# A change to a kernel

A Trainium2 kernel in raw Bass. Each change is traced through the code before it is run; then its result is given, and at the end why.

## The inputs

From the reference program:

~~~python
D_MODEL = 2048
BATCH = 1
SEQ = 512
DEPTH = 1
DEC_BATCH = 8
DEC_SEQ = 4
PAST_LEN = 4096
PAGE_SIZE = 128
N_MEM = 256
POOL_WIDTH = D_MODEL // 2
CONV_WIDTH = D_MODEL - POOL_WIDTH
POOL_WINDOWS = (2, 4, 8, 16)
N_POOL_GROUPS = len(POOL_WINDOWS)
POOL_GC = POOL_WIDTH // N_POOL_GROUPS
POOL_BUF = max(POOL_WINDOWS) - 1
CONV_K = 3
CONV_BUF = CONV_K - 1
N_CONV_HEADS = 8
IN_COLS = POOL_WIDTH + 3 * CONV_WIDTH
N_XHEADS = 4
XHEAD_DIM = D_MODEL // N_XHEADS
D_FF = 4 * D_MODEL
EPS = 1e-6
kernel_name = "hymba_pool_conv_memxattn_step"
_drawn_inputs = setup_inputs
def setup_inputs(seed: int = 0) -> dict:
    key = jax.random.key(seed)
    ks = jax.random.split(key, 24)
    f = jnp.float32
    n = lambda k, shape, s: jax.random.normal(k, shape, f) * s
    return {
        "x_prompt": n(ks[0], (BATCH, SEQ, D_MODEL), 1.0),
        "x_sample": n(ks[1], (DEC_BATCH, DEC_SEQ, D_MODEL), 1.0),
        "mem_prompt": n(ks[2], (BATCH, N_MEM, D_MODEL), 1.0),
        "cache_mem_k": n(ks[3], (DEPTH, DEC_BATCH, N_MEM, N_XHEADS, XHEAD_DIM), 1.0),
        "cache_mem_v": n(ks[4], (DEPTH, DEC_BATCH, N_MEM, N_XHEADS, XHEAD_DIM), 1.0),
        "state_pool": n(ks[5], (DEPTH, DEC_BATCH, POOL_BUF, POOL_WIDTH), 1.0),
        "state_conv": n(ks[6], (DEPTH, DEC_BATCH, CONV_BUF, CONV_WIDTH), 1.0),
        "norm_mix": 1.0 + n(ks[7], (DEPTH, D_MODEL), 0.05),
        "w_in": n(ks[8], (DEPTH, D_MODEL, IN_COLS), D_MODEL ** -0.5),
        "w_pool": n(ks[9], (DEPTH, N_POOL_GROUPS, POOL_GC, POOL_GC), POOL_GC ** -0.5),
        "pool_scale": 1.0 + n(ks[10], (DEPTH, POOL_WIDTH), 0.05),
        "conv_w": n(ks[11], (DEPTH, CONV_K, CONV_WIDTH), CONV_K ** -0.5),
        "w_out": n(ks[12], (DEPTH, D_MODEL, D_MODEL), D_MODEL ** -0.5),
        "norm_attn": 1.0 + n(ks[13], (DEPTH, D_MODEL), 0.05),
        "norm_mem": 1.0 + n(ks[14], (DEPTH, D_MODEL), 0.05),
        "w_q": n(ks[15], (DEPTH, D_MODEL, D_MODEL), D_MODEL ** -0.5),
        "w_k": n(ks[16], (DEPTH, D_MODEL, D_MODEL), D_MODEL ** -0.5),
        "w_v": n(ks[17], (DEPTH, D_MODEL, D_MODEL), D_MODEL ** -0.5),
        "w_o": n(ks[18], (DEPTH, D_MODEL, D_MODEL), D_MODEL ** -0.5),
        "norm_mlp": 1.0 + n(ks[19], (DEPTH, D_MODEL), 0.05),
        "w_up": n(ks[20], (DEPTH, D_MODEL, D_FF), D_MODEL ** -0.5),
        "w_down": n(ks[21], (DEPTH, D_FF, D_MODEL), D_FF ** -0.5),
        "norm_final": 1.0 + n(ks[22], (D_MODEL,), 0.05),
    }
def setup_inputs(seed=0):
    import zlib
    import numpy as np
    out = dict(_drawn_inputs(seed))
    spreads = {}
    factors = {'norm_attn': 8.0}
    for name, (base, spread) in spreads.items():
        noise = np.random.default_rng([zlib.crc32(name.encode()), seed]).standard_normal(out[name].shape)
        drawn = base * np.exp(spread * noise) if base else spread * noise
        out[name] = __import__('jax').numpy.asarray(drawn.astype(out[name].dtype))
    for name, factor in factors.items():
        out[name] = (out[name] * factor).astype(out[name].dtype)
    return out
~~~

## The kernel

This version passes the check below. Parts that the changes do not touch are left out, as marked.

~~~python
import concourse.bass as bass
from concourse import mybir
from contextlib import ExitStack, contextmanager
F32 = mybir.dt.float32
F32R = mybir.dt.float32r
ACT = mybir.ActivationFunctionType
ALU = mybir.AluOpType
AX = mybir.AxisListType
ds = bass.ds
P = 128
D = 2048
KT = D // P
SEQ, NB, DEC = 512, 8, 4
SAMPLE = NB * DEC
TOK = SEQ + SAMPLE
HALF = TOK // 2
CH = 8
MEM = 256
HEADS, HT = 4, 4
HD = HT * P
# ... lines 21 to 23 left out
POOL_LINE = PAD + SEQ + NB * (PAD + DEC)
# ... lines 25 to 32 left out
G_MIX, G_ATTN, G_MEM, G_MLP, G_FINAL = (KT * n for n in range(5))
POOL_SCALE = 5 * KT
CONV_W = POOL_SCALE + CH
ONES = CONV_W + 3 * CH
IDENT = ONES + P
INV = IDENT + P
# ... lines 39 to 45 stand in the diff
    ("pool_map", 2,  8,  8, 0,  0,  0,  0),
    ("pool_out", 16, 16, 0, 0,  0,  0,  0),
    ("conv_in", 48, 24,  8, 8,  8,  0,  0),
    ("conv_out", 16, 16, 16, 0, 0, 16, 16),
    ("q_proj",  32, 16,  0, 0,  0,  0,  0),
    ("attend_0", 0,  0, 10, 0,  8,  0,  0),
# ... lines 52 to 61 left out
def starts():
    at, out = dict.fromkeys(COUNTS, 0), {}
    for name, *adds in PHASES:
        out[name] = dict(at)
        for key, add in zip(COUNTS, adds):
            at[key] += add
# ... lines 68 to 72 left out
TURNS = 12
# ... lines 74 to 77 left out
class Steps:
    def __init__(self, eng, sem):
        self.eng, self.sem, self.base, self.n = eng, sem, 0, 0
    def did(self, ins):
        ins.then_inc(self.sem, 1)
# ... lines 83 to 85 left out
    def then(self, ins):
        self.did(ins)
        self.settle()
    @contextmanager
    def loop(self, first, last, each):
        before = self.base + self.n
        with self.eng.Fori(first, last) as i:
# ... lines 93 to 96 left out
def build(nc, weights, x_t, mem_t, params, cache_k, cache_v, pool_state, conv_state,
          y_t, k_t, v_out, pool_new, conv_new):
    ctx = ExitStack()
    with ctx:
# ... lines 101 to 106 left out
        a_at = room(KT * 2 * TOK * 4)
        b_at = room(CH * 2 * TOK * 4)
        A = at("inner_a", [P, KT, 2, TOK], F32R, a_at)
        B = at("inner_b", [P, CH, 2, TOK], F32R, b_at)
        MEMS = at("mem_split", [P, KT, 2, MEM], F32R, b_at)
        Q = at("queries", [P, KT, TOK], F32, b_at)
        a_half = a_at + CH * 2 * TOK * 4
        MEM_RAW = at("mem_raw", [P, KT, MEM], F32, a_half)
        Y = at("y_out", [P, KT, TOK], F32, a_at)
        X = at("residual", [P, KT, TOK], F32, room(KT * TOK * 4))
# ... lines 117 to 119 left out
        PAR = at("par", [P, PARAMS], F32, room(PARAMS * 4))
        RSTD = at("rstd", [P, TOK], F32, room(TOK * 4))
        SUMS = at("square_sums", [P, TOK], F32, room(TOK * 4))
        RSTDM = at("rstd_mem", [P, MEM + 2], F32, room((MEM + 2) * 4))
        t_at = room(5 * POOL_LINE * 4)
        TA, TB, TC, TD, TE = (at(f"temp_{n}", [P, POOL_LINE], F32, t_at + n * POOL_LINE * 4) for n in range(5))
# ... lines 126 to 133 left out
        KV = at("kv_heads", [P, 2, UNIT], F32, a_half)
        CACHE_A = at("cache_ring_a", [P, 2, GROUPS, 512], F32, a_half + 8192)
        PT = at("probs_turned", [P, 2, SEQ], F32, a_half + 24576)
        PS = at("sample_probs_turned", [P, 2, 2, P], F32, a_half + 28672)
        OS = at("sample_out", [P, 2, HD], F32, a_half + 30720)
        CACHE_T = at("cache_ring_t", [P, 2, GROUPS, 512], F32, t_at)
        PROBS = at("probs", [P, 12, MEM], F32, t_at)
        KEYS = at("keys_even", [P, UNIT], F32, t_at + 12288)
        assert cnew_at - t_at >= 16384 and CH * 2 * TOK * 4 >= 34816
        M = ctx.enter_context(nc.psum_tensor("psum_main", [P, 4, 512], F32))
        S = ctx.enter_context(nc.psum_tensor("psum_side", [P, 4, 512], F32))
        def sem(name):
            return ctx.enter_context(nc.semaphore(name))
# ... lines 147 to 149 left out
        units_used = sem("units_used")
# ... lines 151 to 156 left out
        squared = sem("squared")
        summed = sem("summed")
        sums_done = sem("sums_done")
        warm = sem("warm")
        var_ready = sem("var_ready")
        root_ready = sem("root_ready")
        y_ready = sem("y_ready")
# ... lines 164 to 170 stand in the diff
        pool_loaded = [sem(f"pool_loaded_{n}") for n in range(2)]
        pool_kept = sem("pool_kept")
        pool_stored = [sem(f"pool_stored_{n}") for n in range(2)]
        group_done = sem("group_done")
        conv_loaded = sem("conv_loaded")
# ... lines 176 to 184 left out
        probs_ready = sem("probs_ready")
        turned = sem("turned")
        turned_out = sem("turned_out")
# ... lines 188 to 193 left out
        def pool_map_out(c):
            return (M, S)[c // 2 % 2][:, 2 * (c % 2):2 * (c % 2) + 2, 0:HALF]
        def turned_at(item):
            return item % 2
        def cache_ring(n):
            return (CACHE_T if n < 2 * SETS else CACHE_A)[:, n % 2]
        def unit(name, extra, n):
            u = START[name]["units"] + n
            return extra + u // RING, u % RING
# ... lines 203 to 207 left out
        def _(sp):
# ... lines 209 to 212 left out
            for n, (k0, k1) in enumerate(MEM_PIECES):
                sp.dma_start(MEM_RAW[:, k0:k1, :], mem_v[:, k0:k1, :]).then_inc(mem_loaded[n], 16)
                if n != 1:
                    load(0, max(0, n - 1))
            with sp.Fori(1, UNITS // RING) as turn:
# ... lines 218 to 222 left out
                load(UNITS // RING, s)
            for t in range(0, KT, 2):
                sp.wait_ge(y_ready, KT + t + 2)
                sp.dma_start(y_t[1, :, t:t + 2, :], Y[:, t:t + 2, HALF:TOK]).then_inc(y_stored[1], 16)
            sp.wait_ge(y_stored[1], 16 * KT // 2)
        @block.gpsimd
# ... lines 229 to 243 stand in the diff
                    pool.dma_start(v_out[i, j], (TC, TD)[j][:, 0:512]).then_inc(v_stored[j], 16)
            for c in range(CH):
                pool.wait_ge(pool_kept, c + 1)
                pool.dma_start(pool_new[c], PNEW[:, c % 2, :]).then_inc(pool_stored[c % 2], 16)
                if c + 2 < CH:
# ... lines 249 to 251 left out
            for j in range(2):
                pool.wait_ge(k_stored[j], 16 * KT // 2)
# ... lines 254 to 292 left out
            for t in range(0, KT, 4):
# ... lines 294 to 298 left out
            pool.wait_ge(y_stored[0], 16 * KT // 4)
        @block.scalar
        def _(act):
# ... lines 302 to 305 left out
            def convert_next(u):
                act.wait_ge(units_used, count(u))
                convert(later(u, RING))
# ... lines 309 to 311 left out
            def square(k, n, source, width):
                act.wait_ge(summed, n - 1)
                act.activation((TA, TB)[k % 2][:, 0:width], source, ACT.Square).then_inc(squared, 1)
            def round_a(t, gain):
                act.activation(A[:, t, 0, :], X[:, t, :], ACT.Identity, scale=PAR[:, gain + t:gain + t + 1]) \
# ... lines 317 to 319 left out
            act.wait_ge(par_loaded, 16)
            for n, (k0, k1) in enumerate(MEM_PIECES):
                act.wait_ge(mem_loaded[n], 16)
                for k in range(k0, k1):
                    act.activation(MEMS[:, k, 0, :], MEM_RAW[:, k, :], ACT.Identity,
# ... lines 325 to 346 stand in the diff
            with act.Fori(0, 8) as i:
                for j in range(4):
                    convert_next(unit("v_proj", i, j))
            root(1, RSTD[:, :])
            s0 = START["pool_in"]
            for c in range(CH):
                for n in range(2):
                    convert_next(unit("pool_in", 0, 2 * c + n))
                act.wait_ge(values, s0["values"] + c + 1)
                act.activation(B[:, c, 0, :], TE[:, 0:TOK], ACT.Copy).then_inc(rounded, 1)
            for g in range(4):
                if g % 2 == 0:
                    act.wait_ge(group_done, g // 2 + 1)
                else:
                    act.wait_ge(units_used, START["pool_map"]["units"] + g // 2 + 1)
# ... lines 362 to 365 left out
                if g % 2 == 1:
                    convert_next(unit("pool_map", 0, g // 2))
            def down(name, extra=0, groups=4):
                with act.Fori(0, groups) as i:
                    for j in range(4):
                        convert_next(unit(name, i + extra, j))
            def down_last(name, gain):
                s = START[name]
                for i in range(4):
                    for j in range(4):
                        t = i * 4 + j
                        convert_next(unit(name, i, j))
                        act.wait_ge(psum_free, t + (s["tiles"] + 1))
                        round_a(t, gain)
                        square(j, t + s["squares"], X[:, t, :], TOK)
            down("pool_out")
            s0 = START["conv_in"]
            for i in range(CH // 2):
                for j in range(2):
                    for n in range(6):
                        convert_next(unit("conv_in", i * 3, 6 * j + n))
                    act.wait_ge(values, i * 2 + (s0["values"] + j + 1))
                    act.activation(B[:, i * 2 + j, 0, :], TB[:, 0:TOK], ACT.Copy).then_inc(rounded, 1)
            down_last("conv_out", G_ATTN)
            root(2, RSTD[:, :])
            with act.Fori(0, 8) as i:
                for j in range(4):
                    convert_next(unit("q_proj", i, j))
            def attend(g):
                for j in range(2):
                    act.wait_ge(negmax_ready, 10 * g + j + 1)
                    for r in range(2):
                        e = 2 * j + r
                        act.activation(PROBS[:, e, :], S[:, 2 + j, r * MEM:r * MEM + MEM], ACT.Exp,
                                       bias=NEGMAX[:, e:e + 1], scale=SCALE,
                                       accum_out=ROWSUM[:, e:e + 1]).then_inc(exps, 1)
                for p in range(8):
                    act.wait_ge(negmax_ready, 10 * g + p + 3)
                    act.activation(PROBS[:, 4 + p, :], M[:, p % 4, 0:MEM], ACT.Exp, bias=NEGMAX[:, 4 + p:5 + p],
# ... lines 405 to 409 left out
                def high_samples(j):
                    item = TURNS * g + (6, 11)[j]
                    act.wait_ge(turned, item + 1)
                    act.activation(tiles[:, HT * j:HT * j + HT, 0, SEQ:TOK],
                                   S[:, turned_at(item), 0:P].rearrange("p (c n) -> p c n", c=HT),
# ... lines 415 to 427 left out
            def up(c):
                s = START["up_0"]
                for i in range(4):
                    for j in range(2):
                        for n in range(2):
                            convert_next(unit("up_0", i + c * 8, 2 * j + n))
                        act.wait_ge(values, c * 8 + i * 2 + (s["values"] + j + 1))
                        act.activation(B[:, i * 2 + j, 0, :], TB[:, 0:TOK], ACT.Copy).then_inc(rounded, 1)
            with act.Fori(0, FF_CHUNKS - 1) as c:
# ... lines 437 to 439 left out
            for h in range(2):
                s = START[f"final_{h}"]
                half = slice(h * HALF, h * HALF + HALF)
                for t in range(KT):
                    if h == 0 or t < KT - RING:
                        convert_next(unit(f"final_{h}", 0, t))
                    act.wait_ge(psum_free, s["tiles"] + t + 1)
                    square(t, t + s["squares"], X[:, t, half], HALF)
                    if h == 1 and t == 3:
                        root(4, RSTD[:, 0:HALF])
            root(5, RSTD[:, HALF:TOK])
        @block.vector
        def _(dve):
            steps = Steps(dve, dve_steps)
# ... lines 454 to 458 left out
            def convert_next(u):
                convert(later(u, RING))
            def add_squares(k, n, out, width):
                dve.wait_ge(squared, n + 1)
                dve.wait_ge(summed, n)
                dve.tensor_tensor(out[:, 0:width], out[:, 0:width], (TA, TB)[k % 2][:, 0:width], ALU.add) \
                    .then_inc(summed, 1)
            def rstd(n, source, out, flat):
                dve.wait_ge(sums_done, n + 1)
                dve.tensor_scalar(out, source, 1.0 / D, EPS, ALU.mult, ALU.add).then_inc(var_ready, 1)
                width = flat.shape[1]
                r, y, z = TC[:, 0:width], TD[:, 0:width], TE[:, 0:width]
                dve.wait_ge(root_ready, n + 1)
                steps.then(dve.reciprocal(y, r))
                steps.then(dve.tensor_tensor(z, y, y, ALU.mult))
                steps.then(dve.scalar_tensor_tensor(z, z, -0.5, flat, ALU.mult, ALU.mult))
                steps.then(dve.scalar_tensor_tensor(flat, z, 1.5, y, ALU.add, ALU.mult))
            def rstd_tokens(n, squares):
                dve.wait_ge(summed, squares)
                dve.wait_ge(sums_done, n + 1)
                steps.did(dve.memset(SUMS[:, :], 0.0))
                rstd(n, S[:, 0:2, 0:HALF], halves(RSTD[:, :]), RSTD[:, :])
            def low_a(t, count_rounded, gain):
                dve.wait_ge(rounded, count_rounded)
                dve.scalar_tensor_tensor(A[:, t, 1, :], X[:, t, :], PAR[:, ds(t + gain, 1)],
                                         A[:, t, 0, :].bitcast(F32), ALU.mult, ALU.subtract).then_inc(a_ready, 1)
# ... lines 485 to 491 stand in the diff
                    dve.wait_ge(rounded, k + 1)
                    dve.scalar_tensor_tensor(MEMS[:, k, 1, :], MEM_RAW[:, k, :], PAR[:, G_MEM + k:G_MEM + k + 1],
                                             MEMS[:, k, 0, :].bitcast(F32), ALU.mult, ALU.subtract) \
# ... lines 495 to 513 stand in the diff
                if j >= 2 or not isinstance(i, int) or i:
                    dve.wait_ge(k_stored[j % 2], i * 32 + 16 * (j // 2))
                product(unit("k_proj", i * 2, 2 * j + 1))
                dve.tensor_tensor((TC, TD)[j % 2][:, 0:MEM], M[:, j, 0:MEM], RSTDM[:, 0:MEM], ALU.mult) \
                    .then_inc(psum_free, 1)
                low_a(t, t + (s0["rounded"] + 1), G_MIX)
                add_squares(j, t + s0["squares"], SUMS, TOK)
                if more:
                    for n in (4, 5):
                        convert_next(unit("k_proj", i * 2, 2 * j + n))
            for j in range(4):
                key_tile(0, j)
            with dve.Fori(1, 3) as i:
                for j in range(4):
                    key_tile(i, j)
            for j in range(4):
                key_tile(3, j, j < 2)
            for j in range(2):
                dve.wait_ge(k_stored[j], 16 * KT // 2)
            for i in range(4):
                for n in range(8):
                    if n < 7:
                        convert_next(unit("v_proj", 2 * i, n))
                product(unit("v_proj", 2 * i, 7))
                for j in range(2):
                    if i:
                        dve.wait_ge(v_stored[j], 16 * i)
                    dve.tensor_scalar((TC, TD)[j][:, 0:512], M[:, 2 * (i % 2) + j, 0:512],
                                      RSTDM[:, MEM + j:MEM + j + 1], None, ALU.mult).then_inc(v_staged, 1)
                convert_next(unit("v_proj", 2 * i, 7))
# ... lines 544 to 547 left out
            steps.then(dve.memset(TA[:, :], 0.0))
# ... lines 549 to 551 left out
            for c in range(CH):
                w = WINDOWS[c // 2]
                ps = M[:, 2 * (c % 2):2 * (c % 2) + 2, 0:HALF]
                convert_next(unit("pool_in", 0, 2 * c))
                product(unit("pool_in", 0, 2 * c + 1))
                dve.wait_ge(values, c) if c else None
                steps.did(dve.tensor_tensor(TA[:, PAD:PAD + HALF], ps[:, 0, :], RSTD[:, 0:HALF], ALU.mult))
                steps.did(dve.tensor_tensor(TA[:, PAD + HALF:PAD + SEQ], ps[:, 1, 0:SEQ - HALF],
                                            RSTD[:, HALF:SEQ], ALU.mult))
                dve.tensor_tensor(own(TA)[:, :, PAD:PAD + DEC], by_row(ps[:, 1, SEQ - HALF:HALF]),
                                  by_row(RSTD[:, SEQ:TOK]), ALU.mult).then_inc(psum_free, 1)
                dve.wait_ge(pool_loaded[c % 2], 16 * (c // 2 + 1))
                steps.then(dve.tensor_copy(own(TA)[:, :, 0:PAD], by_row(PSTATE[:, c % 2, :])))
# ... lines 565 to 567 left out
                steps.then(dve.tensor_copy(PNEW[:, c % 2, 0:POOL_KEEP], TA[:, PAD + SEQ - POOL_KEEP:PAD + SEQ]))
                dve.tensor_copy(by_row(PNEW[:, c % 2, POOL_KEEP:]), own(TA)[:, :, PAD + DEC - POOL_KEEP:]) \
                    .then_inc(pool_kept, 1)
                total, spare, shift = TA, [TC, TD], 1
                while shift < w:
                    out, lo = spare[0], 2 * shift - 1
                    steps.then(dve.tensor_tensor(out[:, lo:POOL_LINE], total[:, lo:POOL_LINE],
                                                 total[:, lo - shift:POOL_LINE - shift], ALU.add))
# ... lines 576 to 578 left out
                steps.then(dve.tensor_tensor(TB[:, 0:w - 1], line(total)[:, 0:w - 1], PAR[:, INV:INV + w - 1],
                                             ALU.mult))
                steps.did(dve.tensor_tensor(TE[:, 0:w - 1], TB[:, 0:w - 1], line(TA)[:, 0:w - 1], ALU.subtract))
                steps.then(dve.scalar_tensor_tensor(TE[:, w - 1:SEQ], line(total)[:, w - 1:], 1.0 / w,
                                                    line(TA)[:, w - 1:], ALU.mult, ALU.subtract))
                dve.scalar_tensor_tensor(by_row(TE[:, SEQ:TOK]), own(total)[:, :, PAD:], 1.0 / w,
                                         own(TA)[:, :, PAD:], ALU.mult, ALU.subtract).then_inc(values, 1)
# ... lines 586 to 598 left out
            def add_to_residual(u, t, j):
                product(u)
                dve.tensor_tensor(halves(X[:, t, :]), M[:, 2 * (j % 2):2 * (j % 2) + 2, 0:HALF],
                                  halves(X[:, t, :]), ALU.add).then_inc(psum_free, 1)
# ... lines 603 to 622 left out
            steps.then(dve.memset(TC[:, 0:CPAD], 0.0))
            with steps.loop(0, CH // 2, 16) as i:
                for j in range(2):
                    c = i * 2 + j
                    def evacuate(n, out):
                        convert_next(unit("conv_in", i * 3, 6 * j + 2 * n))
                        product(unit("conv_in", i * 3, 6 * j + 2 * n + 1))
                        m = 2 * ((3 * j + n) % 2)
                        dve.tensor_tensor(halves(out[:, 0:TOK]), M[:, m:m + 2, 0:HALF], halves(RSTD[:, :]),
                                          ALU.mult).then_inc(psum_free, 1)
                        convert_next(unit("conv_in", i * 3, 6 * j + 2 * n + 1))
                    dve.wait_ge(values, c + s0["values"])
                    dve.wait_ge(b_ready, c + s0["b"])
                    evacuate(0, TA)
                    evacuate(1, TB)
                    dve.wait_ge(psum_free, i * 6 + (s0["tiles"] + 3 * j + 2))
                    steps.did(dve.tensor_tensor(TC[:, CPAD:CPAD + SEQ], TA[:, 0:SEQ], TB[:, 0:SEQ], ALU.mult))
                    steps.did(dve.tensor_tensor(own(TC)[:, :, CPAD:], by_row(TA[:, SEQ:TOK]),
                                                by_row(TB[:, SEQ:TOK]), ALU.mult))
                    steps.then(dve.tensor_copy(own(TC)[:, :, 0:CPAD], by_row(CSTATE[:, c, :])))
                    steps.did(dve.tensor_copy(CNEW[:, c, 0:CPAD], TC[:, SEQ:SEQ + CPAD]))
                    tap = lambda n: PAR[:, ds(c + (CONV_W + n * CH), 1)]
                    steps.then(dve.tensor_scalar(line(TD), line(TC, 2), tap(0), None, ALU.mult))
                    steps.then(dve.scalar_tensor_tensor(line(TD), line(TC, 1), tap(1), line(TD), ALU.mult, ALU.add))
                    steps.then(dve.scalar_tensor_tensor(line(TD), line(TC), tap(2), line(TD), ALU.mult, ALU.add))
                    dve.tensor_copy(by_row(CNEW[:, c, CPAD:]), own(TC)[:, :, DEC:]).then_inc(conv_kept, 1)
                    evacuate(2, TE)
                    dve.wait_ge(psum_free, i * 6 + (s0["tiles"] + 3 * j + 3))
                    dve.wait_ge(conv_kept, c + 1)
                    steps.then(dve.tensor_tensor(TB[:, 0:SEQ], TE[:, 0:SEQ], TD[:, CPAD:CPAD + SEQ], ALU.mult))
                    dve.tensor_tensor(by_row(TB[:, SEQ:TOK]), by_row(TE[:, SEQ:TOK]), own(TD)[:, :, CPAD:],
                                      ALU.mult).then_inc(values, 1)
                    dve.wait_ge(rounded, c + (s0["rounded"] + 1))
                    dve.tensor_tensor(B[:, c, 1, :], TB[:, 0:TOK], B[:, c, 0, :].bitcast(F32), ALU.subtract) \
# ... lines 657 to 659 left out
            with dve.Fori(0, KT // 2) as i:
                for j in range(2):
                    convert_next(unit("q_proj", i, 2 * j))
# ... lines 663 to 665 left out
                    convert_next(unit("q_proj", i, 2 * j + 1))
            def attend(g):
                s = START[f"attend_{g}"]
                def negmax(e, n, scores):
                    steps.then(dve.tensor_reduce(ROWMAX[:, e:e + n], scores, AX.X, ALU.max))
                    dve.tensor_scalar(NEGMAX[:, e:e + n], ROWMAX[:, e:e + n], -SCALE, None, ALU.mult) \
                        .then_inc(negmax_ready, 1)
                def sample_max(j):
                    dve.wait_ge(cache_used, key_set(2 * g + j, SETS))
                    negmax(2 * j, 2, S[:, 2 + j, :].rearrange("p (r m) -> p r m", r=2))
                def prompt_max(p):
                    dve.wait_ge(heads_scored, 8 * g + p + 1)
                    negmax(4 + p, 1, M[:, p % 4, 0:MEM])
                def normalise(e):
                    dve.wait_ge(exps, 12 * g + e + 1)
                    steps.then(dve.reciprocal(ROWINV[:, e:e + 1], ROWSUM[:, e:e + 1]))
                    dve.tensor_scalar(PROBS[:, e, :], PROBS[:, e, :], ROWINV[:, e:e + 1], None, ALU.mult) \
                        .then_inc(probs_ready, 1)
                def copy_turned_samples(j):
                    item = TURNS * g + (0, 5)[j]
                    dve.wait_ge(turned, item + 1)
                    if g or j:
# ... lines 688 to 702 stand in the diff
                        dve.wait_ge(turned, TURNS)
                    dve.tensor_copy(OS[:, r, :], S[:, 2 + r, :]).then_inc(os_copied, 1)
                tiles = A if g == 0 else B
                def low_prompt(c):
                    dve.wait_ge(rounded, s["rounded"] + (1, 2, 3, 5, 6, 7, 8, 10)[c])
                    dve.tensor_tensor(tiles[:, c, 1, 0:SEQ], M[:, c % 4, 0:SEQ],
                                      tiles[:, c, 0, 0:SEQ].bitcast(F32), ALU.subtract).then_inc(b_ready, 1)
                def low_samples(j):
                    dve.wait_ge(rounded, s["rounded"] + (4, 9)[j])
                    head = slice(HT * j, HT * j + HT)
                    dve.tensor_tensor(tiles[:, head, 1, SEQ:TOK],
                                      S[:, turned_at(TURNS * g + (6, 11)[j]), 0:P]
                                      .rearrange("p (c n) -> p c n", c=HT),
                                      tiles[:, head, 0, SEQ:TOK].bitcast(F32), ALU.subtract) \
                        .then_inc(turned_out, 1)
                sample_max(0)
                sample_max(1)
                for e in (0, 1):
                    normalise(e)
                for p in range(4):
                    prompt_max(p)
                    normalise(2 + p)
                copy_turned_samples(0)
                prompt_max(4)
                normalise(6)
                prompt_max(5)
                normalise(7)
# ... lines 730 to 739 stand in the diff
                low_prompt(1)
# ... lines 741 to 750 stand in the diff
                low_prompt(7)
            attend(0)
            down("o_proj_0")
            attend(1)
            down_last("o_proj_1", G_MLP)
            rstd_tokens(3, START["up_0"]["squares"])
            s0 = START["up_0"]
            def up(c):
                with dve.Fori(0, 4) as i:
                    for j in range(2):
                        n = c * 8 + i * 2
                        convert_next(unit("up_0", i + c * 8, 2 * j))
                        product(unit("up_0", i + c * 8, 2 * j + 1))
                        dve.wait_ge(values, n + (s0["values"] + j))
                        dve.scalar_tensor_tensor(halves(TA[:, 0:TOK]), M[:, 2 * j:2 * j + 2, 0:HALF], 0.0,
# ... lines 766 to 768 left out
                        dve.tensor_tensor(TB[:, 0:TOK], TA[:, 0:TOK], TA[:, 0:TOK], ALU.mult).then_inc(values, 1)
                        convert_next(unit("up_0", i + c * 8, 2 * j + 1))
                        dve.wait_ge(rounded, n + (s0["rounded"] + j + 1))
                        dve.tensor_tensor(B[:, i * 2 + j, 1, :], TB[:, 0:TOK], B[:, i * 2 + j, 0, :].bitcast(F32),
                                          ALU.subtract).then_inc(b_ready, 1)
            with dve.Fori(0, FF_CHUNKS - 1) as c:
# ... lines 775 to 777 left out
            def final_tile(h, i, j, more=True):
                t, u, half = i * 4 + j, unit(f"final_{h}", i, j), slice(h * HALF, h * HALF + HALF)
                product(u)
                dve.tensor_tensor(X[:, t, half], M[:, j, 0:HALF], X[:, t, half], ALU.add).then_inc(psum_free, 1)
                if more:
                    convert_next(u)
                n = t + START[f"final_{h}"]["squares"]
                dve.wait_ge(squared, n + 1)
                dve.wait_ge(summed, n)
                dve.tensor_tensor(SUMS[:, half], SUMS[:, half], (TA, TB)[j % 2][:, 0:HALF], ALU.add) \
                    .then_inc(summed, 1)
            def final_rstd(h):
                half = slice(h * HALF, h * HALF + HALF)
                rstd(4 + h, S[:, h, 0:HALF], RSTD[:, half], RSTD[:, half])
            def output(h, t):
                half = slice(h * HALF, h * HALF + HALF)
                dve.scalar_tensor_tensor(Y[:, t, half], X[:, t, half], PAR[:, ds(t + G_FINAL, 1)], RSTD[:, half],
                                         ALU.mult, ALU.mult).then_inc(y_ready, 1)
            with dve.Fori(0, 4) as i:
# ... lines 797 to 803 left out
            with dve.Fori(1, 3) as i:
# ... lines 805 to 811 left out
            for t in range(KT):
                output(1, t)
        @block.tensor
        def _(pe):
            ones, ident = PAR[:, ONES:ONES + P], PAR[:, IDENT:IDENT + P]
            def split_products(outs, weights_at, inner, first, last):
                passes = [(WHI, 0), (WHI, 1), (WLO, 0)]
                for n, (w, part) in enumerate(passes):
                    for out, moving in zip(outs, inner(part)):
                        ins = pe.matmul(out, weights_at(w), moving, start=first and n == 0,
                                        stop=last and n == len(passes) - 1)
                return ins
            def multiply(u, m, tiles, k0, first, last, ready=None):
                pe.wait_ge(split_ready, count(u))
                outs = [M[:, 2 * m + h, 0:HALF] for h in range(2)]
                for kk in range(CH):
# ... lines 828 to 830 left out
                    ins = split_products(
# ... lines 832 to 834 left out
                ins.then_inc(units_used, 1)
            def up_tile(name, extra, n, t, ready=None, between=None):
# ... lines 837 to 839 left out
                if between:
                    between()
                multiply(unit(name, extra, n + 1), m, A, CH, False, True, ready)
            def up(name, tiles, extra=0, t0=None, first=0):
                t0 = START[name]["tiles"] if t0 is None else t0
                with pe.Fori(first, tiles // 2) as i:
                    for j in range(2):
                        up_tile(name, i + extra, 2 * j, i * 2 + j + t0)
            def down(name, tiles, ready, extra=0, t0=None, apart=False):
# ... lines 849 to 857 left out
                with pe.Fori(1 if apart else 0, 4) as i:
                    group(i, range(4))
            def sum_squares(n, squares, halves=(0, 1)):
                pe.wait_ge(summed, squares)
                for h in halves:
                    ins = pe.matmul(S[:, h, 0:HALF], ones, SUMS[:, h * HALF:h * HALF + HALF], start=True, stop=True)
                ins.then_inc(sums_done, 1)
# ... lines 865 to 867 left out
            def key_tile(i, j, peeled, between=None):
                if not peeled:
                    pe.wait_ge(psum_free, i * 4 + (j - 3))
                for half in range(2):
                    u = unit("k_proj", i * 2, 2 * j + half)
                    pe.wait_ge(split_ready, count(u))
                    for kk in range(CH):
                        k = CH * half + kk
                        if peeled and j == 0:
                            pe.wait_ge(mem_ready, k + 1)
# ... lines 878 to 894 stand in the diff
            def value_tile(extra, i):
                for n in range(8):
                    u = unit("v_proj", extra, 8 * i + n)
                    pe.wait_ge(split_ready, count(u))
                    for kk in range(2):
                        for mt in range(2):
                            for x, (part, w) in enumerate(((0, WHI), (0, WLO), (1, WHI))):
                                ins = pe.matmul(M[:, 2 * i + mt, 0:512],
                                                MEMS[:, 2 * n + kk, part, mt * P:mt * P + P],
                                                w[:, u[1], kk * 512:kk * 512 + 512],
                                                start=(n + kk + x == 0), stop=(n == 7 and kk == 1 and x == 2))
                    ins.then_inc(units_used, 1)
            for i in range(2):
                pe.wait_ge(psum_free, KT - 2 + 2 * i)
# ... lines 909 to 913 left out
            pe.wait_ge(a_ready, KT)
# ... lines 915 to 920 left out
            for c in range(CH):
# ... lines 922 to 930 left out
                for kk in range(2):
                    pe.wait_ge(b_ready, 2 * g + kk + 1)
                    col = ((g % 2 * 2 + kk) * 2 + n) * P
                    ins = split_products(
                        [out[:, h, :] for h in range(2)], lambda w: w[:, u[1], col:col + P],
                        lambda part: [B[:, 2 * g + kk, part, h * HALF:h * HALF + HALF] for h in range(2)],
                        kk == 0, kk == 1)
                if n == 1:
                    ins.then_inc(units_used if g % 2 else group_done, 1)
            down("pool_out", B, ready_by(psum_free, lambda k: s0["tiles"] + max(5, k + 1)), apart=True)
            s1 = START["conv_in"]
            with pe.Fori(0, CH // 2) as i:
# ... lines 943 to 950 left out
            first_pair("q_proj", 2, START["q_proj"]["squares"], KT)
            def keys_of_caches(h, n):
                at, r = key_set(h, n), n // 2
                pe.wait_ge(cache_loaded[at % 2], 16 * (at // 2 + 1))
                for kk in range(2):
                    k = n % 2 * 2 + kk
                    for j in range(GROUPS):
                        ins = pe.matmul(S[32 * j:32 * j + 32, 2 + h % 2, r * MEM:r * MEM + MEM],
                                        Q[:, HT * h + k, SEQ:TOK], cache_ring(at)[:, j, kk * MEM:kk * MEM + MEM],
                                        start=k == 0, stop=k == HT - 1)
                ins.then_inc(cache_used, 1)
# ... lines 962 to 971 left out
            up("q_proj", KT, first=6)
            def attend(g):
                s = START[f"attend_{g}"]
                def prompt_scores(p):
                    j, tt = p // 4, p % 4
                    h = 2 * g + j
                    if tt == 0:
# ... lines 979 to 981 left out
                    elif p % 2 == 0:
                        pe.wait_ge(psum_free, s["tiles"] - 1 + p // 2)
                    for dk in range(HT):
                        keys = KV[:, 1, dk * MEM:dk * MEM + MEM] if j else KEYS[:, dk * MEM:dk * MEM + MEM]
                        ins = pe.matmul(M[:, p % 4, 0:MEM], Q[:, HT * h + dk, tt * P:tt * P + P], keys,
                                        start=dk == 0, stop=dk == HT - 1)
                    ins.then_inc(heads_scored, 1)
                def turn_bank(item):
                    item += TURNS * g
                    if item >= 2:
                        pe.wait_ge(turned_out, item - 1)
                    return S[:, turned_at(item), :]
                def turn_sample_probs(j):
                    pe.wait_ge(probs_ready, 12 * g + 2 * j + 2)
                    out = turn_bank((0, 5)[j])
                    for mt in range(2):
                        for r in range(2):
# ... lines 999 to 1012 stand in the diff
                        if j:
                            pe.wait_ge(os_copied, 4 * g + r + 1)
                        else:
                            pe.wait_ge(exps, 12 * g + 2 * r + 2)
                        pe.wait_ge(turned_out, TURNS * g + (1, 6)[j])
                    pe.wait_ge(cache_loaded[at % 2], 16 * (at // 2 + 1))
                    for i in range(GROUPS):
                        ins = pe.matmul(S[32 * i:32 * i + 32, 2 + r, :], PS[:, mt, r, 32 * i:32 * i + 32],
                                        cache_ring(at)[:, i, :], start=mt == 0, stop=mt == 1)
                    ins.then_inc(cache_used, 1)
                def turn_samples_out(j):
                    pe.wait_ge(os_copied, 4 * g + 2 * j + 2)
                    out = turn_bank((6, 11)[j])
                    for m in range(HT):
                        for r in range(2):
                            own = OWN + r * SAMPLE
                            ins = pe.matmul(out[:, m * SAMPLE:m * SAMPLE + SAMPLE], OS[:, r, m * P:m * P + P],
                                            PAR[:, own:own + SAMPLE], start=r == 0, stop=r == 1)
                    ins.then_inc(turned, 1)
                def prompt_out(c):
                    j, n = c // HT, c % HT
                    if n == 0:
                        pe.wait_ge(values_loaded[j], 16 * (g + 1))
                        pe.wait_ge(turned_out, TURNS * g + (5, 11)[j])
                    if j:
                        pe.wait_ge(b_ready, s["b"] + n + 1)
                    elif n == 0:
                        pe.wait_ge(exps, 12 * g + 12)
                    for mt in range(2):
                        col = mt * HD + n * P
                        ins = pe.matmul(M[:, c % 4, 0:SEQ], KV[:, j, col:col + P], PT[:, mt, :],
                                        start=mt == 0, stop=mt == 1)
                    ins.then_inc(pv_done, 1)
                for p in range(4):
                    prompt_scores(p)
                turn_sample_probs(0)
                prompt_scores(4)
                prompt_scores(5)
# ... lines 1051 to 1059 stand in the diff
                prompt_out(1)
                values_of_caches(1, 0)
# ... lines 1062 to 1072 stand in the diff
                prompt_out(7)
            def attended(g):
                def wait(k):
                    pe.wait_ge(b_ready, START[f"attend_{g}"]["b"] + max(6, k + 1))
                    if k in (0, HT):
                        pe.wait_ge(turned_out, TURNS * g + (12 if k else 7))
# ... lines 1079 to 1091 left out
            first_pair("up_0", 3, s2["squares"], 2 * KT)
            up("up_0", CH, first=1)
            down("down_0", B, ready_by(b_ready, lambda k: s2["b"] + k + 1))
            with pe.Fori(1, FF_CHUNKS - 1) as c:
# ... lines 1096 to 1100 left out
            def final_tile(h, i, j):
# ... lines 1102 to 1104 left out
                for k in range(CH):
                    if h == 0 and j == 0:
                        pe.wait_ge(b_ready, START[last]["b"] + k + 1)
                    ins = split_products([M[:, j, 0:HALF]], lambda w: w[:, u[1], k * P:k * P + P],
                                         lambda part: [B[:, k, part, h * HALF:h * HALF + HALF]],
                                         k == 0, k == CH - 1)
                ins.then_inc(units_used, 1)
            pe.wait_ge(psum_free, START["final_0"]["tiles"] - 1)
            with pe.Fori(0, 4) as i:
# ... lines 1114 to 1119 left out
            with pe.Fori(1, 4) as i:
# ... lines 1121 to 1123 left out
def layout(np, inputs):
# ... lines 1125 to 1128 left out
    def over_half(w):
        return w.reshape(CH, P, KT, P).transpose(2, 1, 0, 3).reshape(KT, P, UNIT)
    w_in, w_out, w_o = a["w_in"][0], a["w_out"][0], a["w_o"][0]
    w_up, w_down = a["w_up"][0], a["w_down"][0]
    half = CH * P
    def turned(v):
        return v.reshape(4, -1, *v.shape[1:])[::-1].reshape(v.shape)
    conv = over_all(w_in[:, half:]).reshape(3, CH, 2, P, UNIT)
    conv = conv[[1, 2, 0]].transpose(1, 0, 2, 3, 4).reshape(6 * CH, P, UNIT)
    units = [
        over_all(a["w_k"][0]),
        a["w_v"][0].reshape(8, 2, P, 4, 512).transpose(3, 0, 2, 1, 4).reshape(32, P, UNIT),
        over_all(turned(w_in[:, :half].T).T),
# ... lines 1142 to 1195 left out
~~~

## The check

Each version is built for the chip and then run in the instruction-level simulator with its race detector on. The run must end, and the outputs must be finite and agree with the reference within bounds. A version can fail by a data race, a semaphore race, a deadlock, NaN or inf, wrong values, a read of memory that it has not written, or a refusal by the build. The simulator fills memory that was never written with NaN and refuses most reads of bytes that still belong to an earlier tile. The race detector takes semaphore waits and drains, with what follows from them, as order. Queue order serves between TensorE's matmuls and transposes, except in the row-tile case below; on another engine it does not order a compute instruction's write after an earlier compute instruction's read, whatever the distance. It also counts as data races, when nothing orders them, two engines on one PSUM bank and 32-partition quadrant, reads included; two matmuls from different row tiles of one tiling mode into one bank and quadrant; and two Pool instructions in which different Q7 cores both read or both write the same 16 partitions, the cores being counted from each operand's start partition. A wait on an engine's compute instruction covers its earlier compute instructions. Most reads of SBUF or PSUM bytes last written under another tensor's name are refused, padding included.

## Change 1, to the kernel above

~~~diff
--- before.py
+++ after.py
@@ -39,7 +39,7 @@
 OWN = INV + PAD
 PARAMS = OWN + 2 * SAMPLE
 PHASES = [
-    ("mem",      0,  0, 16, 0,  0,  0, 16),
+    ("mem",      0,  0, 16, 0,  0,  0,  8),
     ("k_proj",  32, 16, 16, 0,  0, 16, 16),
     ("v_proj",  32,  0,  0, 0,  0,  0,  0),
     ("pool_in", 16,  8,  8, 8,  8,  0,  0),
@@ -164,7 +164,7 @@
         y_stored = [sem(f"y_stored_{n}") for n in range(2)]
         par_loaded = sem("par_loaded")
         mem_loaded = [sem(f"mem_loaded_{n}") for n in range(len(MEM_PIECES))]
-        x_loaded = [sem(f"x_loaded_{n}") for n in range(4)]
+        x_loaded = [sem(f"x_loaded_{n}") for n in range(KT // 2)]
         k_stored = [sem(f"k_stored_{n}") for n in range(2)]
         v_stored = [sem(f"v_stored_{n}") for n in range(2)]
         v_staged = sem("v_staged")
@@ -229,15 +229,21 @@
         def _(pool):
             x_v = x_t.rearrange("(k p) n -> p k n", p=P)
             pool.wait_ge(mem_loaded[len(MEM_PIECES) - 1], 16)
-            for n in range(4):
-                pool.dma_start(X[:, 4 * n:4 * n + 4, :], x_v[:, 4 * n:4 * n + 4, :]).then_inc(x_loaded[n], 16)
+            def load_x(n):
+                pool.dma_start(X[:, 2 * n:2 * n + 2, :], x_v[:, 2 * n:2 * n + 2, :]).then_inc(x_loaded[n], 16)
+            load_x(0)
+            for n in range(1, 3):
+                pool.wait_ge(units_used, 2 * n)
+                load_x(n)
             pool.dma_start(CSTATE[:, :, :], conv_state).then_inc(conv_loaded, 16)
             for n in range(2):
                 pool.dma_start(PSTATE[:, n, :], pool_state[n]).then_inc(pool_loaded[n], 16)
-            with pool.Fori(0, KT // 2) as i:
+            for i in range(KT // 2):
                 for j in range(2):
                     pool.wait_ge(psum_free, i * 2 + (j + 1))
                     pool.dma_start(k_t[i * 2 + j], (TC, TD)[j][:, 0:MEM]).then_inc(k_stored[j], 16)
+                if i + 3 < KT // 2:
+                    load_x(i + 3)
             with pool.Fori(0, D // 512) as i:
                 for j in range(2):
                     pool.wait_ge(v_staged, i * 2 + (j + 1))
@@ -325,22 +331,22 @@
                                    scale=PAR[:, G_MEM + k:G_MEM + k + 1]).then_inc(rounded, 1)
                 if n in (0, 2, 4):
                     convert((0, n // 2))
-            for k in range(KT):
+            for k in range(CH):
                 if k >= 2:
                     act.wait_ge(summed, k - 1)
-                act.activation((TA, TB)[k % 2][:, 0:MEM], MEM_RAW[:, k, :], ACT.Square).then_inc(squared, 1)
-                if k == 3:
+                act.activation((TA, TB)[k % 2][:, 0:2 * MEM].rearrange("p (a m) -> p a m", a=2),
+                               MEM_RAW[:, 2 * k:2 * k + 2, :], ACT.Square).then_inc(squared, 1)
+                if k == 1:
                     convert((0, 3))
-                elif k % 4 == 3:
-                    convert_next(unit("k_proj", 0, k // 4 - 1))
-            for n in (3,):
-                convert_next(unit("k_proj", 0, n))
+                elif k % 2 == 1:
+                    convert_next(unit("k_proj", 0, k // 2 - 1))
             root(0, RSTDM[:, :])
+            convert_next(unit("k_proj", 0, 3))
             for t in range(KT):
-                if t % 4 == 0:
-                    act.wait_ge(x_loaded[t // 4], 16)
+                if t % 2 == 0:
+                    act.wait_ge(x_loaded[t // 2], 16)
                 round_a(t, G_MIX)
-                square(t, t + KT, X[:, t, :], TOK)
+                square(t, t + CH, X[:, t, :], TOK)
                 if t < KT - 2:
                     for n in (4, 5):
                         convert_next(unit("k_proj", 0, 2 * t + n))
@@ -485,7 +491,7 @@
             def product(u):
                 dve.wait_ge(units_used, count(u))
             steps.did(dve.memset(SUMS[:, :], 0.0))
-            steps.then(dve.memset(RSTDM[:, 0:MEM], 0.0))
+            steps.then(dve.memset(TE[:, 0:2 * MEM], 0.0))
             dve.wait_ge(par_loaded, 16)
             for n, (k0, k1) in enumerate(MEM_PIECES):
                 for k in range(k0, k1):
@@ -495,19 +501,19 @@
                         .then_inc(mem_ready, 1)
                 if n in (0, 2, 4):
                     convert((0, n // 2))
-            for k in range(KT):
+            for k in range(CH):
                 dve.wait_ge(squared, k + 1)
                 if k:
                     dve.wait_ge(summed, k)
-                dve.tensor_tensor(RSTDM[:, 0:MEM], RSTDM[:, 0:MEM], (TA, TB)[k % 2][:, 0:MEM], ALU.add) \
+                dve.tensor_tensor(TE[:, 0:2 * MEM], TE[:, 0:2 * MEM], (TA, TB)[k % 2][:, 0:2 * MEM], ALU.add) \
                     .then_inc(summed, 1)
-                if k == 3:
+                if k == 1:
                     convert((0, 3))
-                elif k % 4 == 3:
-                    convert_next(unit("k_proj", 0, k // 4 - 1))
-            convert_next(unit("k_proj", 0, 3))
+                elif k % 2 == 1:
+                    convert_next(unit("k_proj", 0, k // 2 - 1))
             dve.wait_ge(warm, 1)
             rstd(0, S[:, 0, 0:MEM + 2], RSTDM[:, :], RSTDM[:, :])
+            convert_next(unit("k_proj", 0, 3))
             s0 = START["k_proj"]
             def key_tile(i, j, more=True):
                 t = i * 4 + j
@@ -688,15 +694,14 @@
                         dve.wait_ge(cache_used, value_set(2 * g, SETS) if j else value_set(1, SETS))
                     dve.tensor_copy(PS[:, :, :, :].rearrange("p a r n -> p (a r n)"), S[:, turned_at(item), :]) \
                         .then_inc(turned_out, 1)
-                def copy_turned(j):
-                    if g or j:
+                def copy_turned(j, tt):
+                    item = TURNS * g + (1, 7)[j] + tt
+                    if (g or j) and tt == 0:
                         dve.wait_ge(pv_done, HT * (2 * g + j))
-                    for tt in range(4):
-                        item = TURNS * g + (1, 7)[j] + tt
-                        dve.wait_ge(turned, item + 1)
-                        dve.tensor_copy(PT[:, :, tt * P:tt * P + P],
-                                        S[:, turned_at(item), 0:2 * P].rearrange("p (a b) -> p a b", a=2)) \
-                            .then_inc(turned_out, 1)
+                    dve.wait_ge(turned, item + 1)
+                    dve.tensor_copy(PT[:, :, tt * P:tt * P + P],
+                                    S[:, turned_at(item), 0:2 * P].rearrange("p (a b) -> p a b", a=2)) \
+                        .then_inc(turned_out, 1)
                 def copy_samples_out(j, r):
                     dve.wait_ge(cache_used, value_set(2 * g + j, 2 * r + 2))
                     if g and not j:
@@ -730,10 +735,14 @@
                 copy_samples_out(0, 0)
                 prompt_max(6)
                 normalise(8)
+                copy_turned(0, 0)
                 prompt_max(7)
-                for e in (9, 10, 11):
-                    normalise(e)
-                copy_turned(0)
+                normalise(9)
+                copy_turned(0, 1)
+                normalise(10)
+                copy_turned(0, 2)
+                normalise(11)
+                copy_turned(0, 3)
                 copy_samples_out(0, 1)
                 low_prompt(0)
                 copy_turned_samples(1)
@@ -741,10 +750,13 @@
                 low_prompt(2)
                 low_samples(0)
                 copy_samples_out(1, 0)
+                copy_turned(1, 0)
+                copy_turned(1, 1)
                 low_prompt(3)
-                copy_turned(1)
+                copy_turned(1, 2)
+                copy_turned(1, 3)
+                copy_samples_out(1, 1)
                 low_prompt(4)
-                copy_samples_out(1, 1)
                 low_prompt(5)
                 low_prompt(6)
                 low_samples(1)
@@ -878,17 +890,20 @@
                         ins = split_products([M[:, j, 0:MEM]], lambda w: w[:, u[1], kk * P:kk * P + P],
                                              lambda part: [MEMS[:, k, part, :]], k == 0, k == KT - 1)
                     ins.then_inc(units_used, 1)
-                    if half == 0 and between:
+                    if half == 1 and between:
                         between()
             def sum_memory():
-                pe.wait_ge(summed, KT)
-                pe.matmul(S[:, 0, 0:MEM], ones, RSTDM[:, 0:MEM], start=True, stop=True)
+                pe.wait_ge(summed, CH)
+                for a in range(2):
+                    pe.matmul(S[:, 0, 0:MEM], ones, TE[:, a * MEM:a * MEM + MEM], start=a == 0, stop=a == 1)
                 for j in range(2):
-                    ins = pe.matmul(S[:, 0, MEM + j:MEM + j + 1], RSTDM[:, j * P:j * P + P], ones[:, 0:1],
-                                    start=True, stop=True)
+                    for a in range(2):
+                        col = a * MEM + j * P
+                        ins = pe.matmul(S[:, 0, MEM + j:MEM + j + 1], TE[:, col:col + P], ones[:, 0:1],
+                                        start=a == 0, stop=a == 1)
                 ins.then_inc(sums_done, 1)
             for j in range(4):
-                key_tile(0, j, True, sum_memory if j == 3 else None)
+                key_tile(0, j, True, sum_memory if j == 2 else None)
             with pe.Fori(1, KT // 4) as i:
                 for j in range(4):
                     key_tile(i, j, False)
@@ -999,14 +1014,13 @@
                             col = (2 * mt + r) * P
                             ins = pe.transpose(out[:, col:col + P], PROBS[:, 2 * j + r, mt * P:mt * P + P], ident)
                     ins.then_inc(turned, 1)
-                def turn_probs(j):
-                    for tt in range(4):
-                        e = 4 + 4 * j + tt
-                        pe.wait_ge(probs_ready, 12 * g + e + 1)
-                        out = turn_bank((1, 7)[j] + tt)
-                        for mt in range(2):
-                            ins = pe.transpose(out[:, mt * P:mt * P + P], PROBS[:, e, mt * P:mt * P + P], ident)
-                        ins.then_inc(turned, 1)
+                def turn_probs(j, tt):
+                    e = 4 + 4 * j + tt
+                    pe.wait_ge(probs_ready, 12 * g + e + 1)
+                    out = turn_bank((1, 7)[j] + tt)
+                    for mt in range(2):
+                        ins = pe.transpose(out[:, mt * P:mt * P + P], PROBS[:, e, mt * P:mt * P + P], ident)
+                    ins.then_inc(turned, 1)
                 def values_of_caches(j, n):
                     at, r, mt = value_set(2 * g + j, n), n // 2, n % 2
                     if mt == 0:
@@ -1051,9 +1065,12 @@
                 values_of_caches(0, 0)
                 values_of_caches(0, 1)
                 prompt_scores(6)
+                turn_probs(0, 0)
                 prompt_scores(7)
-                turn_probs(0)
+                turn_probs(0, 1)
                 values_of_caches(0, 2)
+                turn_probs(0, 2)
+                turn_probs(0, 3)
                 values_of_caches(0, 3)
                 prompt_out(0)
                 turn_sample_probs(1)
@@ -1062,11 +1079,14 @@
                 prompt_out(2)
                 turn_samples_out(0)
                 values_of_caches(1, 1)
+                turn_probs(1, 0)
+                turn_probs(1, 1)
                 prompt_out(3)
-                turn_probs(1)
                 values_of_caches(1, 2)
+                turn_probs(1, 2)
+                turn_probs(1, 3)
+                values_of_caches(1, 3)
                 prompt_out(4)
-                values_of_caches(1, 3)
                 prompt_out(5)
                 prompt_out(6)
                 turn_samples_out(1)
~~~

### Trace

1. Hunks in order.
- PHASES: "mem" squares 16→8.
- `x_loaded`: 4→8 semaphores.
- Pool: eight two-tile X loads, some gated by `units_used` or `psum_free`; the k_t loop becomes a Python loop.
- ACT mem squares: eight steps of 2*MEM columns into TA/TB; `root(0)` now comes before the conversion after unit 3; `square(t, t + CH)`.
- DVE: memset and accumulation move from RSTDM to TE[:, 0:512]; the conversion follows `rstd(0)`; `copy_turned` takes tt; attend order changes.
- PE: `between` runs after half 1 of tile 2; `sum_memory` accumulates two TE halves in S bank 0; `turn_probs` takes tt and is spread out; `values_of_caches(1, 3)` precedes `prompt_out(4)`.

2. Square counts. The k_proj base is now 8. ACT mem step k waits `summed, k - 1` for k>=2: k=2 rewrites TA after add 0 (summed 1), k=7 rewrites TB after add 5 (summed 6). For tokens, t=0 has n=8 and waits summed 7, so TA of k=6 is free; t=1 waits 8, so TB of k=7 is free. DVE waits squared n+1 = 9 for t=0 through `s0["squares"]` = 8; t=15 has n=23 on both sides. Later visible users (`down_last`, `final_tile`, `first_pair`) take START. The waits for rstd 1 and sum 1 sit in left-out lines and cannot be checked.

3. Shapes. POOL_LINE exceeds 512 columns, so TA, TB and TE hold 0:512. The ACT output [P,2,256] matches MEM_RAW[:, 2k:2k+2, :], and k=7 ends at tile 15. Every mem piece was waited for in the loop above. All operands are SBUF F32, legal on ACT.

4. Is TE written before its read, and is it free? `steps.then(dve.memset(TE[:, 0:2 * MEM], 0.0))` settles before the adds. Each add waits `summed, k`, so the chain is ordered. PE waits `summed, CH` = 8, the last add. `rstd(0)` writes z = TE[:, 0:258] only after `sums_done` 1, which the last of the matmuls raises. The write after PE's read is closed there.

5. RSTDM loses its memset. Does anything read it first? The printed first write is the tensor_scalar into RSTDM[:, :], all 258 columns, before `var_ready`; ACT's root follows that. The instruction behind `warm` is left out; the DVE still waits for it before writing.

6. `sum_memory` numbers. TE column a*256+m holds squares of tiles k with k%2=a. The first group, start at a=0 and stop at a=1, adds both over partitions into columns 0:256. Column 256+j takes TE[:, a*256+j*128 ...] against ones[:, 0:1], giving token j*128+p on partition p. Could a start spoil another group? The Trainium skill's PSUM page says `first_mm` clears bits over the whole bank but no data; each group is finished before the next starts, so the sums stand. Squares of all 16 tiles are included.

7. Can the conversion order block? Slots hold four units. k=1 converts unit 3, k=3,5,7 give units 4,5,6, needing units_used 1,2,3. PE reaches `sum_memory` after unit 5, so it needs nothing beyond those. DVE goes to rstd, ACT to root, neither needing unit 7. Both then convert after unit 3, which needs units_used 4, already past. PE takes unit 6, then unit 7. At t=0 both convert after units 4 and 5. No cycle.

8. X loads. Load 0 waits for mem only. Load 1 waits units_used 2 and load 2 units_used 4, met by units already convertible before ACT needs any X. In the k_t loop i=0 waits psum_free 1 and 2, then loads piece 3 (tiles 6,7). Tile 1's psum_free needs low_a(0) only, hence piece 0. Middle: i=2 waits psum_free 6, where DVE has finished low_a(4), piece 2, loaded; it brings piece 5. Last: i=4 waits 10, needing low_a(8) from piece 4, loaded at i=1 after psum_free 4; it brings piece 7 for tiles 14,15. i=5 to 7 load nothing. ACT waits `x_loaded[t // 2]` before each even tile; DVE's X read follows `rounded`. Each piece has its own semaphore at 16. X has its own room.

9. MEM_RAW lies under A tiles 8 to 15. ACT's `round_a(8)` comes after `square(7)`, which waited summed 14, so all squares reading MEM_RAW and the DVE's earlier low parts are complete. Queue order alone is not needed.

10. Turn items. PE issues 0; 1; 2; 3,4; 5; 6; 7,8; 9,10; 11: rising. DVE releases 0; 1; 2; 3; 4; 5; 6; 7,8; 9,10; 11 in the same order. `turn_bank` waits item-1 releases, so the earlier item in that bank (item-2) is out. ACT's read of item 6 in bank 0 ends before low_samples raises turned_out to 7, which item 8 awaits.

11. First half of attend. After scores 6, PE turns e=4 needing probs_ready 5 (g=1: 17); DVE normalises 8 and then copies after turned 2. Scores 7 follow. DVE: prompt_max(7), normalise(9), copy item 2, which needs PE item 2 (turned_out 1). Item 3 comes after `values_of_caches(0, 2)`, whose waits on exps 12g+4 and turned_out 12g+1 are both met. Items 3 and 4 await turned_out 2 and 3; DVE supplies each between normalises 10 and 11, and those need only exps of scores already issued. copy_samples_out(0, 1) then awaits values (0, 3). `prompt_out(0)` waits turned_out 12g+5 and exps 12g+12. Closed for both g by the printed waits.

12. Second half: does PT get overwritten while prompt_out(3) reads it? Items 7 and 8 are turned before prompt_out(3), but the copy keeps `dve.wait_ge(pv_done, HT * (2 * g + j))`: 4 for g=0, 12 for g=1, counting prompt_out(3). Later tt copies follow that wait on the queue. Does that wait cycle? Item 7 needs turned_out 6 and item 8 needs 7 (low_samples(0), earlier in DVE order than the copies). PE then runs prompt_out(3) with no DVE dependency on the copies. DVE copies 7,8; low_prompt(3) needs ACT's rounded 5. PE items 9,10 await turned_out 8,9, supplied. PE values (1,2) waits os_copied 4g+2, met.

13. End: values (1,3) precedes prompt_out(4), while DVE copies 9,10 and then copy_samples_out(1,1), which needs values (1,3). prompt_out(4) waits turned_out 12g+11 and b_ready +1. That wait covers all PT copies. cache_used order stays (0,0)…(1,3). M bank 0 was read by ACT and DVE before that b_ready. No bank is shared by two engines here without a wait that orders them.

14. Weighing. No fault emerged from printed lines. The riskiest new access is the early turning with PT overwritten for the second head, closed by the pv_done wait at tt==0; next is TE reuse by rstd, closed by sums_done. Residual risk lies in left-out waits that might hold an old square count. The forecast is a pass.

Verdict before the run: it passes the check (chance of passing: 85 in 100).

### Result

The version passed the check.

## Why change 1 passed

A near version deadlocked:

~~~text
DeadlockException: Deadlock detected!
simulate(): machine quiescent with 41 timeline(s) still parked — deadlock:
  core 0 I-11967: parked on SemWait { wait: SyncWait { sync_type: semaphore, id: 105, ant_name: Some("split_ready"), wait_mode: sem_ge_reg, wait_value: None, wait_reg: Some("SP_tmp_104") }, receive_overhead_ns: 0 }
  core 0 I-172: parked on SemWait { wait: SyncWait { sync_type: semaphore, id: 106, ant_name: Some("units_used"), wait_mode: sem_ge_imm, wait_value: Some(10), wait_reg: None }, receive_overhead_ns: 8 }
[cut]
~~~

From that version to this one:

~~~diff
--- before.py
+++ after.py
@@ -230,15 +230,19 @@
             x_v = x_t.rearrange("(k p) n -> p k n", p=P)
             pool.wait_ge(mem_loaded[len(MEM_PIECES) - 1], 16)
-            for n in range(KT // 2):
-                if n:
-                    pool.wait_ge(units_used, 4 * n - 2)
+            def load_x(n):
                 pool.dma_start(X[:, 2 * n:2 * n + 2, :], x_v[:, 2 * n:2 * n + 2, :]).then_inc(x_loaded[n], 16)
+            load_x(0)
+            for n in range(1, 3):
+                pool.wait_ge(units_used, 2 * n)
+                load_x(n)
             pool.dma_start(CSTATE[:, :, :], conv_state).then_inc(conv_loaded, 16)
             for n in range(2):
                 pool.dma_start(PSTATE[:, n, :], pool_state[n]).then_inc(pool_loaded[n], 16)
-            with pool.Fori(0, KT // 2) as i:
+            for i in range(KT // 2):
                 for j in range(2):
                     pool.wait_ge(psum_free, i * 2 + (j + 1))
                     pool.dma_start(k_t[i * 2 + j], (TC, TD)[j][:, 0:MEM]).then_inc(k_stored[j], 16)
+                if i + 3 < KT // 2:
+                    load_x(i + 3)
             with pool.Fori(0, D // 512) as i:
                 for j in range(2):
@@ -343,5 +347,5 @@
                     act.wait_ge(x_loaded[t // 2], 16)
                 round_a(t, G_MIX)
-                square(t, t + KT, X[:, t, :], TOK)
+                square(t, t + CH, X[:, t, :], TOK)
                 if t < KT - 2:
                     for n in (4, 5):
~~~

The easiest place to break was the square count. Since "mem" now adds 8 squares, `summed` stands at 8 when token tiles start. ACT's `square(t, t + CH, X[:, t, :], TOK)` waits `summed` 7 at t=0, and DVE's add then waits `squared` 9, which that square supplies.

The near version had `square(t, t + KT, ...)`, so ACT waited `summed` 15 while DVE waited `squared` 9. Neither could move, and units 8 and 9 were never converted. `units_used` stopped at 8. Pool, waiting for `4 * n - 2`, passed 2 and 6 and parked at 10, as the message shows.

Its Pool order held a second cycle. All X loads stood before the k_t stores, while DVE's tile 2 waits `k_stored[0]` before releasing anything. With only the count corrected, PE could reach `units_used` 12 while Pool would ask for 14 (not run). The printed 10 therefore fits the count mismatch. In this version the stores of tiles 0 and 1 are issued right after `psum_free` 1 and 2, and `load_x(i + 3)` follows them. The rule is the code's: a wait value must be reachable from increments that do not depend on it.

On a chip. No chip run of this version is shown, and a pass in the simulator leaves that open.

The trace in hindsight. The forecast was right. Steps 2 and 8 decided it: square numbering at base 8, and X loads interleaved with stores. Three false details:
- Step 8, "needs low_a(0) only": DVE's order also puts `add_squares` of tile 0 before tile 1's release, hence ACT's square 0.
- Step 9, "under A tiles 8 to 15": MEM_RAW is 16384 bytes per partition, a tile is 4352, so it covers tiles 8 to 11.
- Step 11, "DVE supplies each between normalises 10 and 11": `turned_out` 2 comes from `copy_turned(0, 0)`, after `normalise(8)`, and 3 from `copy_turned(0, 1)`, after `normalise(9)`; both (plus 12g) stand before `normalise(10)`. The wait still closes.

Step 8 never follows DVE's `k_stored` wait at tile 2. Steps 2 and 5 rested partly on left-out lines (later sums, `warm`); the pass settles the doubt about an old square count there.

To carry over. When a phase's number of semaphore increments shrinks, recompute the base in each user of that semaphore; when loads on a queue gain waits, check that stores behind them are not needed to meet those waits.
